# A change to a kernel

A Trainium2 kernel in Tile for eight cores. Each change is traced through the code before it is run; then its result is given, and at the end why.

## The inputs

From the reference program:

~~~python
D_MODEL = 1024
BATCH = 1
SEQ = 1024
DEPTH = 1
PLE_DIM = 256
D_MIX = D_MODEL
GDN_HEADS = 4
GDN_DK = 128
GDN_DV = 128
GDN_QK_W = GDN_HEADS * GDN_DK
GDN_V_W = GDN_HEADS * GDN_DV
GDN_CONV = 4
GDN_CHUNK = 64
CONF_CH = D_MIX - GDN_V_W
CONF_WIDTH = 31
N_GROUPS = 8
EXPERTS_PER_GROUP = 8
N_EXPERTS = N_GROUPS * EXPERTS_PER_GROUP
TOP_K = 2
D_EXPERT = 256
MOE_BLOCK = 128
EPS = 1e-6
IN_COLS = 2 * GDN_QK_W + 2 * GDN_V_W + 2 * GDN_HEADS + 2 * CONF_CH
kernel_name = 'hybrid_gdn_conformer_hmoe_block'
_drawn_inputs = setup_float32
def setup_float32(seed: int = 0) -> dict:
    key = jax.random.key(0)
    ks = jax.random.split(key, 24)
    f32 = jnp.float32
    def nrm(k, shape, scale):
        return jax.random.normal(k, shape, f32) * scale
    def gain(k, shape):
        return 1.0 + 0.05 * jax.random.normal(k, shape, f32)
    dt = jnp.exp(jax.random.uniform(ks[5], (DEPTH, GDN_HEADS), f32, np.log(1e-3), np.log(1e-1)))
    return {
        'x': nrm(ks[0], (BATCH, SEQ, D_MODEL), 1.0),
        'p': nrm(ks[1], (DEPTH, BATCH, SEQ, PLE_DIM), 1.0),
        'g_mix': gain(ks[2], (DEPTH, D_MODEL)),
        'w_in': nrm(ks[3], (DEPTH, D_MODEL, IN_COLS), D_MODEL ** -0.5),
        'w_conv_qkv': nrm(ks[4], (DEPTH, GDN_CONV, 2 * GDN_QK_W + GDN_V_W), GDN_CONV ** -0.5),
        'a_log': jnp.log(jax.random.uniform(ks[6], (DEPTH, GDN_HEADS), f32, 1.0, 16.0)),
        'dt_bias': dt + jnp.log(-jnp.expm1(-dt)),
        'g_gdn_out': gain(ks[7], (DEPTH, GDN_DV)),
        'b_glu': nrm(ks[8], (DEPTH, 2 * CONF_CH), 0.02),
        'w_conv_dw': nrm(ks[9], (DEPTH, CONF_WIDTH, CONF_CH), CONF_WIDTH ** -0.5),
        'b_conv_dw': nrm(ks[10], (DEPTH, CONF_CH), 0.02),
        'ln_conv_g': gain(ks[11], (DEPTH, CONF_CH)),
        'ln_conv_b': nrm(ks[12], (DEPTH, CONF_CH), 0.02),
        'w_out': nrm(ks[13], (DEPTH, D_MIX, D_MODEL), D_MIX ** -0.5),
        'g_moe': gain(ks[14], (DEPTH, D_MODEL)),
        'w_group_router': nrm(ks[15], (DEPTH, D_MODEL, N_GROUPS), D_MODEL ** -0.5),
        'w_expert_router': nrm(ks[16], (DEPTH, D_MODEL, N_EXPERTS), D_MODEL ** -0.5),
        'w_up': nrm(ks[17], (DEPTH, N_EXPERTS, D_MODEL, 2 * D_EXPERT), D_MODEL ** -0.5),
        'w_down': nrm(ks[18], (DEPTH, N_EXPERTS, D_EXPERT, D_MODEL), D_EXPERT ** -0.5),
        'g_ple': gain(ks[19], (DEPTH, D_MODEL)),
        'w_ple_gate': nrm(ks[20], (DEPTH, D_MODEL, D_MODEL), D_MODEL ** -0.5),
        'w_ple_proj': nrm(ks[21], (DEPTH, PLE_DIM, D_MODEL), PLE_DIM ** -0.5),
        'g_final': gain(ks[22], (D_MODEL,)),
    }
def setup_float32(seed=0):
    import zlib
    import numpy as np
    out = dict(_drawn_inputs(seed))
    spreads = {}
    factors = {'b_glu': 3.714, 'ln_conv_b': 4.496, 'g_ple': 6.908}
    for name, (base, spread) in spreads.items():
        noise = np.random.default_rng([zlib.crc32(name.encode()), seed]).standard_normal(out[name].shape)
        drawn = base * np.exp(spread * noise) if base else spread * noise
        out[name] = __import__('jax').numpy.asarray(drawn.astype(out[name].dtype))
    for name, factor in factors.items():
        out[name] = (out[name] * factor).astype(out[name].dtype)
    return out
def setup_inputs():
    return {k: jnp.asarray(v).astype(jnp.bfloat16) for k, v in setup_float32(0).items()}
~~~

## The kernel

This version passes the check below. Parts that the changes do not touch are left out, as marked.

~~~python
import math
import concourse.bass as bass
from concourse import mybir
from concourse.masks import make_identity
from concourse.libnrt import PhysicalAddress, get_dma_mask_from_physical, logical_to_physical_core_id
A = mybir.AluOpType
F = mybir.ActivationFunctionType
X = mybir.AxisListType
f32 = mybir.dt.float32
bf = mybir.dt.bfloat16
u32 = mybir.dt.uint32
ALL = [list(range(8))]
EPS = 1e-6
CAP = 16
def input_shard_spec():
    h4 = ("core_a", "core_b")
    return {
        "w_conv_dw": (None, None, h4),
        "b_conv_dw": (None, h4),
    }
def kernel(tc, ins, outs):
    nc = tc.nc
    out = outs[0]
    V, S, G, T = nc.vector, nc.scalar, nc.gpsimd, nc.tensor
# ... lines 25 to 34 left out
    with P0c as P0, PSc as PS:
        def ps(tag="ps"):
            return PS.tile([128, 512], f32, name=tag, tag=tag, bufs=5 if tag == "ps" else 3)
        def psb(tag="ps"):
            return PS.tile([128, 1024], bf, name=tag + "b", tag=tag, bufs=5 if tag == "ps" else 3)
        def a2a(o, i, pat="R P S F -> S P R F", rep=False):
            with tc.collective(replica_groups=ALL, shared_outs=[o], sems=1) as cc:
                (recv,) = cc.sems
                if rep:
                    inc = cc.remote_dma_broadcast_einops(o, i, remote_sem=recv, repeat=pat)
                else:
                    inc = cc.remote_dma_broadcast_einops(o, i, remote_sem=recv, rearrange=pat)
                cc.wait_inc(recv, inc, acquire=[o])
        t = lambda n, s, d=bf: P0.tile(s, d, name=n)
        wpp = t("wpp", [128, 2, 1024])
# ... lines 50 to 54 left out
        mixc = t("mixc", [128, 8, 64])
        mixg = t("mixg", [128, 8, 64])
        ident = t("ident", [128, 128])
        vT = t("vT", [128, 24], f32)
# ... lines 59 to 65 left out
        mhalf = t("mhalf", [128, 8], f32)
        phalf = t("phalf", [128, 8], f32)
        ones = t("ones", [128, 128])
# ... lines 69 to 71 left out
        P1 = P1c.__enter__()
        q1 = lambda n, s, d=bf: P1.tile(s, d, name=n)
        f2 = lambda n: P1.tile([128, 512], f32, name=n, tag="f2", bufs=4)
        PEc = tc.sbuf_pool(name="pe", bufs=1, side="right")
        PE_ = PEc.__enter__()
        qe = lambda n, s, d=bf: PE_.tile(s, d, name=n)
        wo = q1("wo", [128, 8, 1024])
        xm = PE_.tile([128, 4, 1024], bf, name="xm", tag="xmdw")
        xh = qe("xh", [32, 1024])
        wi = qe("wi", [128, 6, 8, 128])
# ... lines 82 to 92 left out
        cols = [512, 0, 1024, 2056, 2568, 1536]
        def ldw(b):
            nc.sync.dma_start(out=wi[:, b, :, :], in_=wik[:, :, bass.ds(hd * 128 + cols[b], 128)])
        S.dma_start(out=vA[0:8, :], in_=ins["g_mix"][0].rearrange("(k p) -> k p", p=128))
        for i in range(4):
            nc.sync.dma_start(out=xm[:, i, :], in_=x[bass.ds(j * 512 + 128 * i, 128), :])
        S.dma_start(out=wba[:], in_=wik[:, :, 2048:2056])
        S.dma_start(out=al4[:], in_=ins["a_log"][:, :].broadcast_to([128, 4]))
        S.dma_start(out=dt4[:], in_=ins["dt_bias"][:, :].broadcast_to([128, 4]))
# ... lines 102 to 127 left out
        nc.sync.dma_start(out=wo[:], in_=ins["w_out"][0].rearrange("(k p) c -> p k c", p=128))
        def ldu(e):
            nc.sync.dma_start(out=wu[:, e], in_=wup[bass.ds(pid * 64 + 8 * e, 8)].rearrange("k p c -> p k c"))
        def sel(o, pat, op, base, cm, fill=0.0):
            G.affine_select(o, o, pattern=pat, compare_op=op, fill=fill, base=base, channel_multiplier=cm)
        S.preload_act_table_set("natural_log_exp_and_others")
# ... lines 134 to 143 left out
        onef = q1("onef", [128, 128], f32)
# ... lines 145 to 153 left out
        pv = psb("pf")
        T.transpose(pv[:, 0:8], vA[0:8, :], ident[0:8, 0:8])
        V.tensor_copy(gA[:, 0:8], pv[:, 0:8])
        n1 = qe("n1", [128, 8, 544])
        jk_ = lambda: P1.tile([128, 1024], bf, name="junk", tag="f2", bufs=4)
        def tr_x(src, P, c0, w):
            pt = psb()
            for k in range(8):
                T.transpose(pt[:, k * 128 : k * 128 + w], src[:, k * 128 : k * 128 + 128], ident[0:P, 0:P])
            V.tensor_tensor(
                n1[:, :, c0 : c0 + w],
                pt[:].rearrange("p (k t) -> p k t", k=8)[:, :, 0:w],
                gA[:, 0:8].unsqueeze(2).broadcast_to([128, 8, w]),
                A.mult,
            )
# ... lines 169 to 173 left out
        pba = ps("pf")
# ... lines 175 to 187 left out
        R = qe("R", [128, 544], f32)
        pR = ps("pf")
        for i in range(4):
            T.matmul(pR[:, 128 * i : 128 * i + 128], lhsT=onef[:], rhs=dR[:, i, :], start=True, stop=True)
        pRh = ps("pf")
# ... lines 193 to 217 left out
        pvq = psb("pf")
# ... lines 219 to 237 left out
        oc = q1("oc", [128, 128])
# ... lines 239 to 247 left out
        vt = q1("vt", [128, 512])
        def proj(b):
            for hf in (1, 0):
                c = slice(272 * hf, 272 * hf + 272)
                pp_ = ps("pf" if b else "ps")
                for k in range(8):
                    T.matmul(pp_[:, 0:272], lhsT=wi[:, b, k, :], rhs=n1[:, k, c], start=(k == 0), stop=(k == 7))
                V.tensor_tensor(raw[:, b, c], pp_[:, 0:272], R[:, c], A.mult)
        def conv4(b):
            pc = ps("pf" if b else "ps")
            db = [1, 0, 2][b]
            for i in range(4):
                T.matmul(pc[:], lhsT=dq[:, 3 * i + db, :], rhs=raw[:, b, 29 + i : 29 + i + 512], start=(i == 0), stop=(i == 3))
            th = f2("th")
            S.activation(th[:], pc[:], F.Tanh, scale=0.5)
            dst = vt[:] if b == 2 else kq[:, b, :]
            V.scalar_tensor_tensor(dst, th[:], 1.0, pc[:], A.add, A.mult)
# ... lines 265 to 275 left out
        S.activation(ay, ay, F.Exp, scale=-1.0)
# ... lines 277 to 280 left out
        gt = gt_[:].rearrange("p (i c) -> p i c", i=4)
        for i in range(4):
            V.tensor_scalar(gt[:, i, :], tri[:], g[:, i : i + 1], None, A.mult)
        pg = ps("pf")
# ... lines 285 to 288 left out
        eg = sc[:, 24:40]
# ... lines 290 to 295 left out
        Dm = q1("Dm", [128, 512], f32)
# ... lines 297 to 301 left out
        kT, qT = kq[:, 0, :], kq[:, 1, :]
        k2 = P1.tile([128, 512], bf, name="k2", tag="kq2")
# ... lines 304 to 307 left out
        sk, br2, sq, ngc = sc[:, 40:44], sc[:, 44:48], sc[:, 48:52], sc[:, 52:56]
# ... lines 309 to 313 left out
        LT = q1("LT", [128, 4, 128])
        qkT = q1("qkT", [128, 4, 128])
        Dm3 = Dm[:].rearrange("p (i c) -> p i c", i=4)
        Tm = q1("Tm", [128, 4, 128])
        Um = q1("Um", [128, 4, 128])
# ... lines 319 to 355 left out
        vk = q1("vk", [128, 4, 256])
        kd = q1("kd", [128, 2, 4, 128])
# ... lines 358 to 374 left out
        dg = q1("dg", [128, 8, 128])
        G.tensor_tensor(dg[:], ident[:].unsqueeze(1).broadcast_to([128, 8, 128]), eg[:, 8:16].unsqueeze(2).broadcast_to([128, 8, 128]), A.mult)
        pvb = psb("pf")
# ... lines 378 to 386 left out
        bcv, ggo, bu, bgh = vB2[:, 0:1], vB2[:, 1:2], vB2[:, 2:3], vB2[:, 3:4]
        dwu = PE_.tile([128, 4096], bf, name="dwu", tag="xmdw")
        dw2 = dwu[:, 0:2048].rearrange("p (b g c) -> p b g c", b=2, g=16)
        u2 = dwu[:, 2048:3136].rearrange("p (b t) -> p b t", b=2)
        for hf in range(2):
            G.tensor_tensor(
                dwu[:, 1024 * hf : 1024 * hf + 1024].rearrange("p (a c) -> p a c", a=16),
                sel4[:].unsqueeze(1).broadcast_to([128, 16, 64]),
                vCT[:, 16 * hf : 16 * hf + 16].unsqueeze(2).broadcast_to([128, 16, 64]),
                A.mult,
            )
        G.memset(u2[64:128, :, 543:544], 0.0)
        fz = lambda n: P1.tile([128, 512], f32, name=n, tag="fz", bufs=3)
        u = qe("u", [128, 544])
        for hf in range(2):
            c = slice(272 * hf, 272 * hf + 272)
            pgt = ps("pf")
            for k in range(8):
                T.matmul(pgt[:, 0:272], lhsT=wi[:, 4, k, :], rhs=n1[:, k, c], start=(k == 0), stop=(k == 7))
            tg = fz("tg")
            V.tensor_tensor(tg[:, 0:272], pgt[:, 0:272], R[:, c], A.mult)
            S.activation(tg[:, 0:272], tg[:, 0:272], F.Tanh, scale=0.5, bias=bgh)
            pu = ps("pf")
            for k in range(8):
                T.matmul(pu[:, 0:272], lhsT=wi[:, 3, k, :], rhs=n1[:, k, c], start=(k == 0), stop=(k == 7))
            tu = fz("tu")
            V.tensor_tensor(tu[:, 0:272], pu[:, 0:272], R[:, c], A.mult)
            V.tensor_scalar(tu[:, 0:272], tu[:, 0:272], bu, None, A.add)
            V.scalar_tensor_tensor(u[:, c], tg[:, 0:272], 1.0, tu[:, 0:272], A.add, A.mult)
        V.tensor_scalar(u[:, 0:32], u[:, 0:32], jcol[:], None, A.mult)
        for b in range(2):
            V.tensor_copy(u2[0:64, b, 2:544], u[64 * b : 64 * b + 64, 2:544])
            V.tensor_copy(u2[64:128, b, 2:543], u[64 * b : 64 * b + 64, 3:544])
        wu = t("wu", [128, 8, 8, 512])
        wd = [None]
        def ldu(e):
            nc.sync.dma_start(out=wu[:, e], in_=wup[bass.ds(pid * 64 + 8 * e, 8)].rearrange("k p c -> p k c"))
        def ldd(e):
            nc.sync.dma_start(out=wd[0][:, e], in_=wdn[bass.ds(pid * 16 + 2 * e, 2)].rearrange("k p c -> p k c"))
        def ldue(es, src):
            for e in es:
                V.tensor_copy(wu[0:1, e, 0, 0:1], src)
            for e in es:
                ldu(e)
        V.tensor_copy(gmr[0:1, 0:1], u[0:1, 543:544])
        nc.sync.dma_start(out=gmr[:], in_=ins["g_moe"][:, :].broadcast_to([128, 1024]))
        ldue([0], u[0:1, 543:544])
        cT = q1("cT", [128, 8, 64])
        pcv = ps("pf")
        for g_ in range(16):
            for b in range(2):
                T.matmul(pcv[64 * b : 64 * b + 64, :], lhsT=dw2[:, b, g_, :], rhs=u2[:, b, 2 + 2 * g_ : 514 + 2 * g_], start=(g_ == 0), stop=(g_ == 15), tile_position=(0, 64 * b))
        S.activation(cT[:].rearrange("p a b -> p (a b)"), pcv[:], F.Identity, bias=bcv, scale=0.5)
        a2a(mixc[:], cT[:])
        ldue([1, 2], mixc[0:1, 0, 0:1])
        uw = q1("uw", [128, 4, 256])
        AT = q1("AT", [128, 2, 4, 128])
        for gp in range(2):
            for i in (2 * gp, 2 * gp + 1):
                pU = ps()
                T.matmul(pU[:, 0:256], lhsT=Um[:, i, :], rhs=vk[:, i, :], start=True, stop=True)
                if i % 2:
                    S.activation(uw[:, i, :], pU[:, 0:256], F.Copy, scale=br2[:, i : i + 1])
                else:
                    V.tensor_scalar(uw[:, i, :], pU[:, 0:256], br2[:, i : i + 1], None, A.mult)
            for h in range(2):
                rr = slice(64 * h, 64 * h + 64)
                pA = ps()
                T.matmul(pA[:, 0:256], lhsT=ident[:], rhs=dg[:, 4 * h + 2 * gp : 4 * h + 2 * gp + 2, :], start=True, stop=False, skip_group_check=True)
                for m in range(2):
                    i = 2 * gp + m
                    T.matmul(pA[:, 128 * m : 128 * m + 128], lhsT=uw[:, i, 128:256], rhs=kd[:, h, i, :], start=False, stop=(m == 1), skip_group_check=True)
                if h:
                    V.tensor_copy(AT[:, h, 2 * gp : 2 * gp + 2, :].rearrange("p i c -> p (i c)"), pA[:, 0:256])
                else:
                    S.activation(AT[:, h, 2 * gp : 2 * gp + 2, :].rearrange("p i c -> p (i c)"), pA[:, 0:256], F.Copy)
        Xf = q1("Xf", [128, 9, 128])
        Xp = q1("Xp", [128, 9, 128])
        V.memset(Xp[:, 0, :], 0.0)
        V.tensor_copy(Xf[:, 0, :], ident[:])
        for n in range(8):
            i, h = n // 2, n % 2
            rr = slice(64 * h, 64 * h + 64)
            pX2 = ps()
            T.matmul(pX2[:, 0:128], lhsT=kd[:, h, i, :], rhs=uw[:, i, 0:128], start=True, stop=(n == 0))
            if n:
                T.matmul(pX2[:, 0:128], lhsT=AT[:, h, i, :], rhs=Xp[:, n, :], start=False, stop=True)
            V.tensor_copy(Xp[:, n + 1, :], pX2[:, 0:128])
            if n < 7:
                pX1 = ps()
                T.matmul(pX1[:, 0:128], lhsT=AT[:, h, i, :], rhs=Xf[:, n, :], start=True, stop=True)
                S.activation(Xf[:, n + 1, :], pX1[:, 0:128], F.Copy)
        Sall = q1("Sall", [128, 8, 128])
        ex = tc.collective(replica_groups=ALL, shared_outs=[Sall[:], mixg[:]], sems=2)
        cc = ex.__enter__()
        inc0 = cc.remote_dma_broadcast_einops(Sall[:], Xp[:, 8, :], remote_sem=cc.sems[0], repeat="R P F -> S P R F")
        cc.wait_inc(cc.sems[0], inc0, acquire=[Sall[:]])
        ldue([3], Sall[0:1, 0, 0:1])
        proj(1)
        conv4(1)
        pGq = ps()
        for i in range(4):
            T.matmul(pGq[:, 128 * i : 128 * i + 128], lhsT=kT[:, 128 * i : 128 * i + 128], rhs=qT[:, 128 * i : 128 * i + 128], start=True, stop=True)
        V.tensor_tensor(qkT[:].rearrange("p i c -> p (i c)"), pGq[:], Dm[:], A.mult)
        pE = ps("pf")
        for i in range(4):
            T.matmul(pE[:, 128 * i : 128 * i + 128], lhsT=onef[:], rhs=gt[:, i, :], start=True, stop=True)
        egb = q1("egb", [128, 512])
        S.activation(egb[:], pE[:], F.Exp)
        Qd = q1("Qd", [128, 512])
        V.tensor_tensor(Qd[:], qT, egb[:], A.mult)
        Qe = q1("Qe", [128, 512])
        pQ = ps()
        for i in range(4):
            T.matmul(pQ[:, 128 * i : 128 * i + 128], lhsT=uw[:, i, 128:256], rhs=qkT[:, i, :], start=True, stop=True)
        V.tensor_tensor(Qe[:], Qd[:], pQ[:], A.add)
        pY = ps()
        for n in range(8):
            T.matmul(pY[:, 64 * n : 64 * n + 64], lhsT=Xf[:, n, :], rhs=Qe[:, 64 * n : 64 * n + 64], start=True, stop=True)
        Yt = q1("Yt", [128, 512])
        S.activation(Yt[:], pY[:], F.Copy)
        po_ = ps()
        for i in range(4):
            T.matmul(po_[:, 128 * i : 128 * i + 128], lhsT=uw[:, i, 0:128], rhs=qkT[:, i, :], start=(i == 0), stop=False, skip_group_check=True)
        for n in range(8):
            T.matmul(po_[:, 64 * n : 64 * n + 64], lhsT=Xp[:, n, :], rhs=Qe[:, 64 * n : 64 * n + 64], start=False, stop=False, skip_group_check=True)
        zs = q1("zs", [128, 512])
        pz = ps("pf")
        for k in range(8):
            T.matmul(pz[:], lhsT=wi[:, 5, k, :], rhs=n1[:, k, 32:544], start=(k == 0), stop=(k == 7))
        zr = fz("zr")
        V.tensor_tensor(zr[:], pz[:], R[:, 32:544], A.mult)
        tz = fz("tz")
        S.activation(tz[:], zr[:], F.Tanh, scale=0.5)
        V.tensor_scalar(zr[:], zr[:], ggo, None, A.mult)
        V.scalar_tensor_tensor(zs[:], tz[:], 1.0, zr[:], A.add, A.mult)
        q2 = P1.tile([128, 512], bf, name="q2", tag="kq2")
        V.scalar_tensor_tensor(q2[:], qT, 16.0 * 128.0 * EPS, qT, A.mult, A.mult)
        c2 = P1.tile([128, 512], bf, name="c2", tag="c2yg")
        mc = mixc[:].rearrange("p a b -> p (a b)")
        V.tensor_tensor(c2[:], mc, mc, A.mult)
        pS = ps("pf")
        for h in range(4):
            T.matmul(pS[:, 0:128], lhsT=oc[:], rhs=mc[:, 128 * h : 128 * h + 128], start=(h == 0), stop=(h == 3))
        for a, src in ((0, mc), (1, c2[:])):
            for h in range(4):
                T.matmul(pS[:, 128 + a : 129 + a], lhsT=src[:, 128 * h : 128 * h + 128], rhs=oc[:, 0:1], start=(h == 0), stop=(h == 3))
        lt_ = P1.tile([128, 512], f32, name="lt", tag="fz", bufs=3)
        mu = lt_[:, 0:128]
        V.tensor_copy(lt_[:, 0:130], pS[:, 0:130])
        v1, v2 = lt_[:, 130:131], lt_[:, 131:132]
        V.tensor_tensor(v1, lt_[:, 128:129], lt_[:, 128:129], A.mult)
        V.tensor_tensor(v1, lt_[:, 129:130], v1, A.subtract)
        V.tensor_scalar(v1, v1, 0.0, EPS, A.max, A.add)
        G.tensor_tensor(v1, v1, mhalf[:, 0:1], A.pow)
        dl = lt_[:, 256:384]
        V.tensor_scalar(dl, ident[:], v1, None, A.mult)
        cnb_ = P1.tile([128, 512], f32, name="cnb", tag="fz", bufs=3)
        cnb = cnb_[:].rearrange("p (i c) -> p i c", i=4)
        pS2 = ps("pf")
        T.matmul(pS2[:, 0:128], lhsT=onef[:], rhs=dl, start=True, stop=True)
        cn_ = P1.tile([128, 512], f32, name="cn", tag="fz", bufs=3)
        cn = cn_[:].rearrange("p (i c) -> p i c", i=4)
        V.tensor_tensor(cn, mc.rearrange("p (h c) -> p h c", h=4), mu.unsqueeze(1).broadcast_to([128, 4, 128]), A.subtract)
        for h in range(4):
            V.tensor_scalar(cn[:, h, :], cn[:, h, :], vT[:, 16 + h : 17 + h], None, A.mult)
        V.tensor_tensor(cn, cn, pS2[:, 0:128].unsqueeze(1).broadcast_to([128, 4, 128]), A.mult)
        tl_ = P1.tile([128, 512], f32, name="tl", tag="f2", bufs=4)
        tl = tl_[:].rearrange("p (i c) -> p i c", i=4)
        yc = q1("yc", [128, 4, 128])
        for h in range(4):
            S.activation(tl[:, h, :], cn[:, h, :], F.Tanh, bias=vT[:, 20 + h : 21 + h])
            V.tensor_scalar(cnb[:, h, :], cn[:, h, :], vT[:, 20 + h : 21 + h], None, A.add)
        for h in range(4):
            V.scalar_tensor_tensor(yc[:, h, :], tl[:, h, :], 1.0, cnb[:, h, :], A.add, A.mult)
        tc.keep_in_program_order(S.preload_act_table_set("natural_log_exp_and_others"))
        Sin = q1("Sin", [128, 128])
        o2 = q1("o2", [128, 512])
        oz = q1("oz", [128, 512])
        fr = f2("fr")
        frb = q1("frb", [128, 512])
        yg = P1.tile([128, 8, 64], bf, name="yg", tag="c2yg")
        with tc.manual_schedule(engines={mybir.EngineType.PE}):
            pM = ps()
            T.matmul(pM[:], lhsT=ones[:], rhs=q2[:], start=True, stop=False)
            V.tensor_scalar(Sin[:], Sall[:, bass.ds(vsl, 1), :].rearrange("p a b -> p (a b)"), jcol[:], None, A.mult)
            T.matmul(po_[:], lhsT=Sin[:], rhs=Yt[:], start=False, stop=True, skip_group_check=True)
            S.activation(o2[:], po_[:], F.Square)
            V.tensor_tensor(oz[:], po_[:], zs[:], A.mult)
            T.matmul(pM[:], lhsT=o128[:], rhs=o2[:], start=False, stop=True)
            S.activation(fr[:], pM[:], F.Ln, bias=eps2c[:])
            frb_i = S.activation(frb[:], fr[:], F.Exp, scale=-0.5)
            yg_i = V.tensor_tensor(yg[:].rearrange("p a b -> p (a b)"), oz[:], frb[:], A.mult)
            inc1 = cc.remote_dma_broadcast_einops(mixg[:], yg[:], remote_sem=cc.sems[1], rearrange="R P S F -> S P R F")
        cc.wait_inc(cc.sems[1], inc1, acquire=[mixg[:]])
        ex.__exit__(None, None, None)
        PEc.__exit__(None, None, None)
        PWc = tc.sbuf_pool(name="pw", bufs=1, side="right", reuse_waits="tile")
        PW = PWc.__enter__()
        wd[0] = PW.tile([128, 8, 2, 1024], bf, name="wd")
        V.tensor_copy(wd[0][0:1, 0:4, 0, 0:1], mixg[0:1, 0:4, 0:1])
        V.tensor_copy(wu[0:1, 4:6, 0, 0:1], mixg[0:1, 0:2, 0:1])
        for l, e in ((ldd, 0), (ldd, 1), (ldu, 4), (ldd, 2), (ldd, 3), (ldu, 5)):
# ... lines 590 to 592 left out
        for k in range(2):
            T.transpose(ptp[:, 128 * k : 128 * k + 128], po[:, 128 * k : 128 * k + 128], ident[:])
        if True:
            V.tensor_copy(pT[:].rearrange("p a b -> p (a b)"), ptp[:, 0:256])
        for n in range(2):
# ... lines 598 to 600 left out
            if True:
                S.activation(pph[:, 512 * n : 512 * n + 512], pz2[:], F.Copy, scale=0.5)
        phs = [ps("pf"), ps("pf")]
        for n in range(2):
            T.matmul(phs[n][:], lhsT=ident[:], rhs=xo[:, 512 * n : 512 * n + 512], start=True, stop=False)
            for h in range(4):
                T.matmul(phs[n][:], lhsT=yc[:, h, :], rhs=wo[:, 4 + h, 512 * n : 512 * n + 512], start=False, stop=False)
        for n in range(2):
            for h in range(4):
                T.matmul(phs[n][:], lhsT=mixg[:, 2 * h : 2 * h + 2, :], rhs=wo[:, h, 512 * n : 512 * n + 512], start=False, stop=(h == 3))
        P1c.__exit__(None, None, None)
        with tc.sbuf_pool(name="p2", bufs=1, reuse_waits="tile") as P2:
            q2_ = lambda n, s, d=bf: P2.tile(s, d, name=n)
            st = q2_("st", [128, 24], f32)
            jk = q2_("jk", [128, 512])
            hb = P2.tile([128, 1024], bf, name="hb", tag="hb")
            hT = P2.tile([128, 8, 128], bf, name="hT", tag="hT")
            def tr_h(src, dst, gv):
                for hf in range(2):
                    pt = psb()
                    for kk in range(4):
                        k = 4 * hf + kk
                        T.transpose(pt[:, 128 * kk : 128 * kk + 128], src[:, 128 * k : 128 * k + 128], ident[:])
                    if hf:
                        V.tensor_tensor(dst[:, 4:8, :], pt[:, 0:512].rearrange("p (k t) -> p k t", k=4), gv[:, 4:8].unsqueeze(2).broadcast_to([128, 4, 128]), A.mult)
                    else:
                        for k in range(4):
                            S.activation(dst[:, k, :], pt[:, 128 * k : 128 * k + 128], F.Copy, scale=gv[:, k : k + 1])
            rst_ = st[:, 2:3]
            xr = P2.tile([128, 1024], bf, name="xr", tag="xrof")
# ... lines 631 to 640 left out
            O = q2_("O", [128, 4, 8, 2, 16])
            def build_O(q):
                src = ps_[:].rearrange("p (c i) -> p c i", c=8)[:, :, 2 * q : 2 * q + 2]
                for ii in range(2):
                    r = V.tensor_tensor(O[:, q, :, ii, :], src[:, :, ii].unsqueeze(2).broadcast_to([128, 8, 16]), iob[:].unsqueeze(1).broadcast_to([128, 8, 16]), A.is_equal)
                return r
# ... lines 647 to 667 left out
            with tc.high_priority():
# ... lines 669 to 677 left out
                V.tensor_copy(fi[:, 2:4], i8[:, 8:10])
                V.scalar_tensor_tensor(fi[:, 4:6], fi[:, 0:1].broadcast_to([128, 2]), 8.0, fi[:, 2:4], A.mult, A.add)
                V.tensor_tensor(M12[:], iot[:].unsqueeze(1).broadcast_to([128, 2, 64]), fi[:, 4:6].unsqueeze(2).broadcast_to([128, 2, 64]), A.is_equal)
                for a in range(2):
                    T.matmul(pp2[:, 0:64], lhsT=ut[:], rhs=M12[:, a, :], start=(a == 0), stop=(a == 1))
# ... lines 683 to 686 left out
            with tc.collective(replica_groups=ALL, shared_outs=[r[:] for r in Xr], sems=4) as cc:
                incs = []
                for q in range(4):
                    Xs = P2.tile([128, 8, 8, 32], bf, name="Xs%d" % q, tag="xs", bufs=4)
                    for kp in range(4):
# ... lines 692 to 695 left out
                        dsti = Xs[:, :, 2 * kp : 2 * kp + 2, :].rearrange("p c k f -> p k c f")
                        src = pd[:].rearrange("p (k c f) -> p k c f", k=2, c=8)
                        if kp % 2:
                            S.activation(dsti, src, F.Copy)
                        else:
                            V.tensor_copy(dsti, src)
                    if q < 3:
                        build_O(q + 1)
                    incs.append(cc.remote_dma_broadcast_einops(Xr[q][:].rearrange("p r k f -> p r (k f)"), Xs[:].rearrange("p r k f -> p r (k f)"), remote_sem=cc.sems[q], rearrange="R P S F -> S P R F"))
                for q in range(4):
                    cc.wait_inc(cc.sems[q], incs[q], acquire=[Xr[q][:]])
            mreg.__exit__(None, None, None)
            wpg = [q2_("wpg%d" % a, [128, 4, 1024]) for a in range(2)]
            late = Xr[3][0:1, 0, 0, 0:1]
            for o in (wu[0:1, 6, 0, 0:1], wu[0:1, 7, 0, 0:1]) + tuple(wd[0][0:1, e, 0, 0:1] for e in range(4, 8)):
                G.tensor_copy(o, late)
            for l, e in ((ldd, 4), (ldd, 5), (ldu, 6), (ldd, 6), (ldu, 7), (ldd, 7)):
                l(e)
            pc2 = [ps("pf"), ps("pf")]
            Yps, Yrs, acts = {}, {}, {}
            def up(e):
                xq, io = Xr[e // 2], (e % 2) * 16
                pu = ps()
                for m in (0, 1, 2, 3):
                    for k in range(8):
                        T.matmul(pu[:, 128 * m : 128 * m + 128], lhsT=wu[:, e, k, 128 * m : 128 * m + 128], rhs=xq[:, :, k, io : io + 16], start=(k == 0), stop=(k == 7))
                ta = P2.tile([128, 256], f32, name="ta", tag="ta", bufs=2)
                S.activation(ta[:], pu[:, 0:256], F.Tanh, scale=0.5)
                V.scalar_tensor_tensor(ta[:], ta[:], 1.0, pu[:, 0:256], A.add, A.mult)
                act = P2.tile([128, 2, 128], bf, name="act", tag="act", bufs=2)
                V.tensor_tensor(act[:].rearrange("p a b -> p (a b)"), ta[:], pu[:, 256:512], A.mult)
                acts[e] = act
            def down(e):
                pc, ee = divmod(e, 2)
                if ee == 0:
                    Yps[pc] = P2.tile([128, 2, 1024], bf, name="Yp", tag="xs", bufs=4)
                    Yrs[pc] = P2.tile([128, 2, 1024], bf, name="Yr", tag="yr", bufs=3)
                Yp, act = Yps[pc], acts[e]
                for n in range(2):
                    py = ps()
                    for k in range(2):
                        T.matmul(py[:], lhsT=act[:, k, :], rhs=wd[0][:, e, k, 512 * n : 512 * n + 512], start=(k == 0), stop=(k == 1))
                    if n:
                        S.activation(Yp[:, ee, 512 * n : 512 * n + 512], py[:], F.Copy)
                    else:
                        V.tensor_copy(Yp[:, ee, 512 * n : 512 * n + 512], py[:])
                if pc == 3:
                    a2a(Yrs[pc][:, ee, :], Yp[:, ee, :], "R (S p) d -> S (R p) d")
                elif ee == 1:
                    a2a(Yrs[pc][:], Yp[:], "R (S p) i d -> S (R p) i d")
                    if pc < 2:
                        late = Yrs[pc][0:1, 0, 0:1]
                        G.tensor_copy(wpg[pc][0:1, 0, 0:1], late)
                        nc.sync.dma_start(out=wpg[pc][:], in_=ins["w_ple_gate"][0].rearrange("(k p) c -> p k c", p=128)[:, 4 * pc : 4 * pc + 4, :])
                        if pc == 1:
                            G.tensor_copy(gfin[0:1, 0:1], late)
                            nc.sync.dma_start(out=gfin[:], in_=ins["g_final"][:].unsqueeze(0).broadcast_to([128, 1024]))
            def comb(pc):
                for n in range(2):
                    for ee in range(2):
                        e = 2 * pc + ee
                        T.matmul(pc2[n][:], lhsT=Gm[:, e, :], rhs=Yrs[pc][:, ee, 512 * n : 512 * n + 512], start=(e == 0), stop=(e == 7))
            def overflow():
                nmax = nc.values_load(cmi[0:1, 0:1], min_val=0, max_val=256)
                with tc.If(nmax > CAP):
                    wuF = [P2.tile([128, 4, 512], bf, name="wuF%d" % a, tag="xs", bufs=4) for a in range(2)]
                    wdF = P2.tile([128, 2, 1024], bf, name="wdF", tag="xs", bufs=4)
                    wx = P2.tile([128, 2048], bf, name="wx", tag="xs", bufs=4)
                    xT = wx[:, 0:1024].rearrange("p (k t) -> p k t", k=8)
                    aF = wx[:, 1024:1280].rearrange("p (k t) -> p k t", k=2)
                    tF = P2.tile([128, 256], f32, name="tF", tag="ta", bufs=2)
                    fo = P2.tile([128, 256], f32, name="fo", tag="ta", bufs=2)
# ... lines 768 to 810 left out
            def gates():
                pct = ps("pf")
# ... lines 813 to 830 left out
                OG = P2.tile([128, 8, 8, 16], bf, name="OG", tag="hb2")
# ... lines 832 to 842 left out
            pwm2 = ps("pf")
# ... lines 844 to 860 left out
            hb2 = P2.tile([128, 1024], bf, name="hb2", tag="hb2")
            hT2 = P2.tile([128, 8, 128], bf, name="hT2", tag="hT")
# ... lines 863 to 872 left out
            pwm3 = ps("pf")
# ... lines 874 to 879 left out
            tq = P2.tile([128, 1024], bf, name="tq", tag="hb")
# ... lines 881 to 893 left out
            of = P2.tile([128, 1024], bf, name="of", tag="xrof")
            oa = [P2.tile([128, 8, 256], bf, name="oa%d" % n, tag="xs", bufs=4) for n in range(4)]
            with tc.collective(replica_groups=ALL, shared_outs=[o[:] for o in oa], sems=4) as cc:
# ... lines 897 to 899 left out
                for arm in tc.SwitchCoreId([mybir.EngineType.Pool]):
# ... lines 901 to 909 left out
                    if rank == 0:
                        for n in range(4):
                            cc.wait_inc(cc.sems[n], sum(m.bit_count() for m in masks), acquire=[oa[n][:]])
            with tc.If(pid == 0):
                for n in range(4):
# ... lines 915 to 920 left out
~~~

## The check

Each version is built for the chip and then run in the instruction-level simulator with its race detector on. The run must end, and the outputs must be finite and agree with the reference within bounds. A version can fail by a data race, a semaphore race, a deadlock, NaN or inf, wrong values, a read of memory that it has not written, or a refusal by the build. The simulator fills memory that was never written with NaN and refuses most reads of bytes that still belong to an earlier tile. Tile gives a tile its slot at its first write; tiles of one tag take their slots in the order in which the code first writes them, while other ready work may be reordered; a deadlock over slots is found when the kernel is built. The race detector takes semaphore waits and drains, with what follows from them, as order. Queue order serves between TensorE's matmuls and transposes, except in the row-tile case below; on another engine it does not order a compute instruction's write after an earlier compute instruction's read, whatever the distance. It also counts as data races, when nothing orders them, two engines on one PSUM bank and 32-partition quadrant, reads included; two matmuls from different row tiles of one tiling mode into one bank and quadrant; and two Pool instructions in which different Q7 cores both read or both write the same 16 partitions, the cores being counted from each operand's start partition. A wait on an engine's compute instruction covers its earlier compute instructions. Most reads of SBUF or PSUM bytes last written under another tensor's name are refused, padding included.

## Change 1, to the kernel above

~~~diff
--- before.py
+++ after.py
@@ -425,168 +425,184 @@
             nc.sync.dma_start(out=wd[0][:, e], in_=wdn[bass.ds(pid * 16 + 2 * e, 2)].rearrange("k p c -> p k c"))
         def ldue(es, src):
             for e in es:
-                V.tensor_copy(wu[0:1, e, 0, 0:1], src)
+                G.tensor_copy(wu[0:1, e, 0, 0:1], src)
             for e in es:
                 ldu(e)
         V.tensor_copy(gmr[0:1, 0:1], u[0:1, 543:544])
         nc.sync.dma_start(out=gmr[:], in_=ins["g_moe"][:, :].broadcast_to([128, 1024]))
-        ldue([0], u[0:1, 543:544])
+        ldue([0, 1], u[0:1, 543:544])
+        dE = P1.tile([128, 4, 128], bf, name="dE", tag="kq2")
+        G.tensor_tensor(dE[:], ident[:].unsqueeze(1).broadcast_to([128, 4, 128]), eg[:, 0:4].unsqueeze(2).broadcast_to([128, 4, 128]), A.mult)
+        proj(1)
+        conv4(1)
         cT = q1("cT", [128, 8, 64])
-        pcv = ps("pf")
-        for g_ in range(16):
-            for b in range(2):
-                T.matmul(pcv[64 * b : 64 * b + 64, :], lhsT=dw2[:, b, g_, :], rhs=u2[:, b, 2 + 2 * g_ : 514 + 2 * g_], start=(g_ == 0), stop=(g_ == 15), tile_position=(0, 64 * b))
-        S.activation(cT[:].rearrange("p a b -> p (a b)"), pcv[:], F.Identity, bias=bcv, scale=0.5)
-        a2a(mixc[:], cT[:])
-        ldue([1, 2], mixc[0:1, 0, 0:1])
         uw = q1("uw", [128, 4, 256])
         AT = q1("AT", [128, 2, 4, 128])
-        for gp in range(2):
-            for i in (2 * gp, 2 * gp + 1):
-                pU = ps()
-                T.matmul(pU[:, 0:256], lhsT=Um[:, i, :], rhs=vk[:, i, :], start=True, stop=True)
-                if i % 2:
-                    S.activation(uw[:, i, :], pU[:, 0:256], F.Copy, scale=br2[:, i : i + 1])
-                else:
-                    V.tensor_scalar(uw[:, i, :], pU[:, 0:256], br2[:, i : i + 1], None, A.mult)
-            for h in range(2):
-                rr = slice(64 * h, 64 * h + 64)
-                pA = ps()
-                T.matmul(pA[:, 0:256], lhsT=ident[:], rhs=dg[:, 4 * h + 2 * gp : 4 * h + 2 * gp + 2, :], start=True, stop=False, skip_group_check=True)
-                for m in range(2):
-                    i = 2 * gp + m
-                    T.matmul(pA[:, 128 * m : 128 * m + 128], lhsT=uw[:, i, 128:256], rhs=kd[:, h, i, :], start=False, stop=(m == 1), skip_group_check=True)
-                if h:
-                    V.tensor_copy(AT[:, h, 2 * gp : 2 * gp + 2, :].rearrange("p i c -> p (i c)"), pA[:, 0:256])
-                else:
-                    S.activation(AT[:, h, 2 * gp : 2 * gp + 2, :].rearrange("p i c -> p (i c)"), pA[:, 0:256], F.Copy)
-        Xf = q1("Xf", [128, 9, 128])
+        Xf = q1("Xf", [128, 8, 128])
         Xp = q1("Xp", [128, 9, 128])
-        V.memset(Xp[:, 0, :], 0.0)
-        V.tensor_copy(Xf[:, 0, :], ident[:])
-        for n in range(8):
-            i, h = n // 2, n % 2
-            rr = slice(64 * h, 64 * h + 64)
-            pX2 = ps()
-            T.matmul(pX2[:, 0:128], lhsT=kd[:, h, i, :], rhs=uw[:, i, 0:128], start=True, stop=(n == 0))
-            if n:
-                T.matmul(pX2[:, 0:128], lhsT=AT[:, h, i, :], rhs=Xp[:, n, :], start=False, stop=True)
-            V.tensor_copy(Xp[:, n + 1, :], pX2[:, 0:128])
-            if n < 7:
-                pX1 = ps()
-                T.matmul(pX1[:, 0:128], lhsT=AT[:, h, i, :], rhs=Xf[:, n, :], start=True, stop=True)
-                S.activation(Xf[:, n + 1, :], pX1[:, 0:128], F.Copy)
         Sall = q1("Sall", [128, 8, 128])
-        ex = tc.collective(replica_groups=ALL, shared_outs=[Sall[:], mixg[:]], sems=2)
-        cc = ex.__enter__()
-        inc0 = cc.remote_dma_broadcast_einops(Sall[:], Xp[:, 8, :], remote_sem=cc.sems[0], repeat="R P F -> S P R F")
-        cc.wait_inc(cc.sems[0], inc0, acquire=[Sall[:]])
-        ldue([3], Sall[0:1, 0, 0:1])
-        proj(1)
-        conv4(1)
-        pGq = ps()
-        for i in range(4):
-            T.matmul(pGq[:, 128 * i : 128 * i + 128], lhsT=kT[:, 128 * i : 128 * i + 128], rhs=qT[:, 128 * i : 128 * i + 128], start=True, stop=True)
-        V.tensor_tensor(qkT[:].rearrange("p i c -> p (i c)"), pGq[:], Dm[:], A.mult)
-        pE = ps("pf")
-        for i in range(4):
-            T.matmul(pE[:, 128 * i : 128 * i + 128], lhsT=onef[:], rhs=gt[:, i, :], start=True, stop=True)
-        egb = q1("egb", [128, 512])
-        S.activation(egb[:], pE[:], F.Exp)
         Qd = q1("Qd", [128, 512])
-        V.tensor_tensor(Qd[:], qT, egb[:], A.mult)
         Qe = q1("Qe", [128, 512])
-        pQ = ps()
-        for i in range(4):
-            T.matmul(pQ[:, 128 * i : 128 * i + 128], lhsT=uw[:, i, 128:256], rhs=qkT[:, i, :], start=True, stop=True)
-        V.tensor_tensor(Qe[:], Qd[:], pQ[:], A.add)
-        pY = ps()
-        for n in range(8):
-            T.matmul(pY[:, 64 * n : 64 * n + 64], lhsT=Xf[:, n, :], rhs=Qe[:, 64 * n : 64 * n + 64], start=True, stop=True)
         Yt = q1("Yt", [128, 512])
-        S.activation(Yt[:], pY[:], F.Copy)
-        po_ = ps()
-        for i in range(4):
-            T.matmul(po_[:, 128 * i : 128 * i + 128], lhsT=uw[:, i, 0:128], rhs=qkT[:, i, :], start=(i == 0), stop=False, skip_group_check=True)
-        for n in range(8):
-            T.matmul(po_[:, 64 * n : 64 * n + 64], lhsT=Xp[:, n, :], rhs=Qe[:, 64 * n : 64 * n + 64], start=False, stop=False, skip_group_check=True)
         zs = q1("zs", [128, 512])
-        pz = ps("pf")
-        for k in range(8):
-            T.matmul(pz[:], lhsT=wi[:, 5, k, :], rhs=n1[:, k, 32:544], start=(k == 0), stop=(k == 7))
-        zr = fz("zr")
-        V.tensor_tensor(zr[:], pz[:], R[:, 32:544], A.mult)
-        tz = fz("tz")
-        S.activation(tz[:], zr[:], F.Tanh, scale=0.5)
-        V.tensor_scalar(zr[:], zr[:], ggo, None, A.mult)
-        V.scalar_tensor_tensor(zs[:], tz[:], 1.0, zr[:], A.add, A.mult)
-        q2 = P1.tile([128, 512], bf, name="q2", tag="kq2")
-        V.scalar_tensor_tensor(q2[:], qT, 16.0 * 128.0 * EPS, qT, A.mult, A.mult)
-        c2 = P1.tile([128, 512], bf, name="c2", tag="c2yg")
-        mc = mixc[:].rearrange("p a b -> p (a b)")
-        V.tensor_tensor(c2[:], mc, mc, A.mult)
-        pS = ps("pf")
-        for h in range(4):
-            T.matmul(pS[:, 0:128], lhsT=oc[:], rhs=mc[:, 128 * h : 128 * h + 128], start=(h == 0), stop=(h == 3))
-        for a, src in ((0, mc), (1, c2[:])):
-            for h in range(4):
-                T.matmul(pS[:, 128 + a : 129 + a], lhsT=src[:, 128 * h : 128 * h + 128], rhs=oc[:, 0:1], start=(h == 0), stop=(h == 3))
-        lt_ = P1.tile([128, 512], f32, name="lt", tag="fz", bufs=3)
-        mu = lt_[:, 0:128]
-        V.tensor_copy(lt_[:, 0:130], pS[:, 0:130])
-        v1, v2 = lt_[:, 130:131], lt_[:, 131:132]
-        V.tensor_tensor(v1, lt_[:, 128:129], lt_[:, 128:129], A.mult)
-        V.tensor_tensor(v1, lt_[:, 129:130], v1, A.subtract)
-        V.tensor_scalar(v1, v1, 0.0, EPS, A.max, A.add)
-        G.tensor_tensor(v1, v1, mhalf[:, 0:1], A.pow)
-        dl = lt_[:, 256:384]
-        V.tensor_scalar(dl, ident[:], v1, None, A.mult)
-        cnb_ = P1.tile([128, 512], f32, name="cnb", tag="fz", bufs=3)
-        cnb = cnb_[:].rearrange("p (i c) -> p i c", i=4)
-        pS2 = ps("pf")
-        T.matmul(pS2[:, 0:128], lhsT=onef[:], rhs=dl, start=True, stop=True)
-        cn_ = P1.tile([128, 512], f32, name="cn", tag="fz", bufs=3)
-        cn = cn_[:].rearrange("p (i c) -> p i c", i=4)
-        V.tensor_tensor(cn, mc.rearrange("p (h c) -> p h c", h=4), mu.unsqueeze(1).broadcast_to([128, 4, 128]), A.subtract)
-        for h in range(4):
-            V.tensor_scalar(cn[:, h, :], cn[:, h, :], vT[:, 16 + h : 17 + h], None, A.mult)
-        V.tensor_tensor(cn, cn, pS2[:, 0:128].unsqueeze(1).broadcast_to([128, 4, 128]), A.mult)
-        tl_ = P1.tile([128, 512], f32, name="tl", tag="f2", bufs=4)
-        tl = tl_[:].rearrange("p (i c) -> p i c", i=4)
-        yc = q1("yc", [128, 4, 128])
-        for h in range(4):
-            S.activation(tl[:, h, :], cn[:, h, :], F.Tanh, bias=vT[:, 20 + h : 21 + h])
-            V.tensor_scalar(cnb[:, h, :], cn[:, h, :], vT[:, 20 + h : 21 + h], None, A.add)
-        for h in range(4):
-            V.scalar_tensor_tensor(yc[:, h, :], tl[:, h, :], 1.0, cnb[:, h, :], A.add, A.mult)
-        tc.keep_in_program_order(S.preload_act_table_set("natural_log_exp_and_others"))
         Sin = q1("Sin", [128, 128])
         o2 = q1("o2", [128, 512])
         oz = q1("oz", [128, 512])
-        fr = f2("fr")
         frb = q1("frb", [128, 512])
-        yg = P1.tile([128, 8, 64], bf, name="yg", tag="c2yg")
-        with tc.manual_schedule(engines={mybir.EngineType.PE}):
+        V.tensor_copy(Xf[:, 0, :], ident[:])
+        q2 = P1.tile([128, 512], bf, name="q2", tag="kq2")
+        exc = tc.collective(replica_groups=ALL, shared_outs=[Sall[:], mixc[:], mixg[:]], sems=3)
+        cc = exc.__enter__()
+        with tc.manual_schedule(engines={mybir.EngineType.PE, mybir.EngineType.DVE, mybir.EngineType.Activation}):
+            def mk_uw(gp):
+                for i in (2 * gp, 2 * gp + 1):
+                    pU = ps()
+                    T.matmul(pU[:, 0:256], lhsT=Um[:, i, :], rhs=vk[:, i, :], start=True, stop=True)
+                    if i % 2:
+                        S.activation(uw[:, i, :], pU[:, 0:256], F.Copy, scale=br2[:, i : i + 1])
+                    else:
+                        V.tensor_scalar(uw[:, i, :], pU[:, 0:256], br2[:, i : i + 1], None, A.mult)
+            def mk_AT(gp):
+                for h in range(2):
+                    pA = ps()
+                    T.matmul(pA[:, 0:256], lhsT=ident[:], rhs=dg[:, 4 * h + 2 * gp : 4 * h + 2 * gp + 2, :], start=True, stop=False, skip_group_check=True)
+                    for m in range(2):
+                        i = 2 * gp + m
+                        T.matmul(pA[:, 128 * m : 128 * m + 128], lhsT=uw[:, i, 128:256], rhs=kd[:, h, i, :], start=False, stop=(m == 1), skip_group_check=True)
+                    dst = AT[:, h, 2 * gp : 2 * gp + 2, :].rearrange("p i c -> p (i c)")
+                    if h:
+                        V.tensor_copy(dst, pA[:, 0:256])
+                    else:
+                        S.activation(dst, pA[:, 0:256], F.Copy)
+            pcv = ps("pf")
+            def taps(lo, hi):
+                for g_ in range(lo, hi):
+                    for b in range(2):
+                        T.matmul(pcv[64 * b : 64 * b + 64, :], lhsT=dw2[:, b, g_, :], rhs=u2[:, b, 2 + 2 * g_ : 514 + 2 * g_], start=(g_ == 0), stop=(g_ == 15), tile_position=(0, 64 * b))
+            TAP = [0, 2, 4, 7, 9, 12, 14, 16]
+            pks = {}
+            def kdm(n):
+                i, h = n // 2, n % 2
+                pks[n] = ps()
+                T.matmul(pks[n][:, 0:128], lhsT=kd[:, h, i, :], rhs=uw[:, i, 0:128], start=True, stop=(n == 0))
+            def xfm(n):
+                i, h = n // 2, n % 2
+                pX1 = ps()
+                T.matmul(pX1[:, 0:128], lhsT=AT[:, h, i, :], rhs=Xf[:, n, :], start=True, stop=True)
+                V.tensor_copy(Xf[:, n + 1, :], pX1[:, 0:128])
+            mk_uw(0)
+            kdm(0)
+            S.activation(Xp[:, 1, :], pks[0][:, 0:128], F.Copy)
+            mk_uw(1)
+            mk_AT(0)
+            kdm(1)
+            mk_AT(1)
+            pE = ps("pf")
+            T.matmul(pE[:], lhsT=ones[:], rhs=dE[:].rearrange("p i c -> p (i c)"), start=True, stop=True)
+            for n in range(1, 8):
+                i, h = n // 2, n % 2
+                T.matmul(pks[n][:, 0:128], lhsT=AT[:, h, i, :], rhs=Xp[:, n, :], start=False, stop=True)
+                S.activation(Xp[:, n + 1, :], pks[n][:, 0:128], F.Copy)
+                if n < 7:
+                    kdm(n + 1)
+                xfm(n - 1)
+                if n == 1:
+                    pGq = ps("pf")
+                    for i in range(4):
+                        T.matmul(pGq[:, 128 * i : 128 * i + 128], lhsT=kT[:, 128 * i : 128 * i + 128], rhs=qT[:, 128 * i : 128 * i + 128], start=True, stop=True)
+                    V.tensor_tensor(qkT[:].rearrange("p i c -> p (i c)"), pGq[:], Dm[:], A.mult)
+                if n == 2:
+                    V.tensor_tensor(Qd[:], qT, pE[:], A.mult)
+                if n == 3:
+                    pQ = ps("pf")
+                    for i in range(4):
+                        T.matmul(pQ[:, 128 * i : 128 * i + 128], lhsT=uw[:, i, 128:256], rhs=qkT[:, i, :], start=True, stop=True)
+                    V.tensor_tensor(Qe[:], Qd[:], pQ[:], A.add)
+                taps(TAP[n - 1], TAP[n])
+            inc0 = cc.remote_dma_broadcast_einops(Sall[:], Xp[:, 8, :], remote_sem=cc.sems[0], repeat="R P F -> S P R F")
+            S.activation(cT[:].rearrange("p a b -> p (a b)"), pcv[:], F.Identity, bias=bcv, scale=0.5)
+            inc2 = cc.remote_dma_broadcast_einops(mixc[:], cT[:], remote_sem=cc.sems[1], rearrange="R P S F -> S P R F")
+            cc.wait_inc(cc.sems[0], inc0, acquire=[Sall[:]])
+            pY = ps()
+            for n in range(8):
+                T.matmul(pY[:, 64 * n : 64 * n + 64], lhsT=Xf[:, n, :], rhs=Qe[:, 64 * n : 64 * n + 64], start=True, stop=True)
+            S.activation(Yt[:], pY[:], F.Copy)
+            pz = ps("pf")
+            for k in range(8):
+                T.matmul(pz[:], lhsT=wi[:, 5, k, :], rhs=n1[:, k, 32:544], start=(k == 0), stop=(k == 7))
+            zr = fz("zr")
+            V.tensor_tensor(zr[:], pz[:], R[:, 32:544], A.mult)
+            tz = fz("tz")
+            S.activation(tz[:], zr[:], F.Tanh, scale=0.5)
+            pl_ = S.preload_act_table_set("natural_log_exp_and_others")
+            po_ = ps()
+            for i in range(4):
+                T.matmul(po_[:, 128 * i : 128 * i + 128], lhsT=uw[:, i, 0:128], rhs=qkT[:, i, :], start=(i == 0), stop=False, skip_group_check=True)
+            for n in range(8):
+                T.matmul(po_[:, 64 * n : 64 * n + 64], lhsT=Xp[:, n, :], rhs=Qe[:, 64 * n : 64 * n + 64], start=False, stop=False, skip_group_check=True)
+            V.scalar_tensor_tensor(q2[:], qT, 16.0 * 128.0 * EPS, qT, A.mult, A.mult)
             pM = ps()
             T.matmul(pM[:], lhsT=ones[:], rhs=q2[:], start=True, stop=False)
+            V.tensor_scalar(zr[:], zr[:], ggo, None, A.mult)
             V.tensor_scalar(Sin[:], Sall[:, bass.ds(vsl, 1), :].rearrange("p a b -> p (a b)"), jcol[:], None, A.mult)
+            V.scalar_tensor_tensor(zs[:], tz[:], 1.0, zr[:], A.add, A.mult)
             T.matmul(po_[:], lhsT=Sin[:], rhs=Yt[:], start=False, stop=True, skip_group_check=True)
             S.activation(o2[:], po_[:], F.Square)
             V.tensor_tensor(oz[:], po_[:], zs[:], A.mult)
             T.matmul(pM[:], lhsT=o128[:], rhs=o2[:], start=False, stop=True)
+            fr = f2("fr")
             S.activation(fr[:], pM[:], F.Ln, bias=eps2c[:])
-            frb_i = S.activation(frb[:], fr[:], F.Exp, scale=-0.5)
-            yg_i = V.tensor_tensor(yg[:].rearrange("p a b -> p (a b)"), oz[:], frb[:], A.mult)
-            inc1 = cc.remote_dma_broadcast_einops(mixg[:], yg[:], remote_sem=cc.sems[1], rearrange="R P S F -> S P R F")
-        cc.wait_inc(cc.sems[1], inc1, acquire=[mixg[:]])
-        ex.__exit__(None, None, None)
+            S.activation(frb[:], fr[:], F.Exp, scale=-0.5)
+            yg = q1("yg", [128, 8, 64])
+            V.tensor_tensor(yg[:].rearrange("p a b -> p (a b)"), oz[:], frb[:], A.mult)
+            inc1 = cc.remote_dma_broadcast_einops(mixg[:], yg[:], remote_sem=cc.sems[2], rearrange="R P S F -> S P R F")
+            cc.wait_inc(cc.sems[1], inc2, acquire=[mixc[:]])
+            cc.wait_inc(cc.sems[2], inc1, acquire=[mixg[:]])
+            c2 = q1("c2", [128, 512])
+            mc = mixc[:].rearrange("p a b -> p (a b)")
+            V.tensor_tensor(c2[:], mc, mc, A.mult)
+            pS = ps("pf")
+            for h in range(4):
+                T.matmul(pS[:, 0:128], lhsT=oc[:], rhs=mc[:, 128 * h : 128 * h + 128], start=(h == 0), stop=(h == 3))
+            for a, src in ((0, mc), (1, c2[:])):
+                for h in range(4):
+                    T.matmul(pS[:, 128 + a : 129 + a], lhsT=src[:, 128 * h : 128 * h + 128], rhs=oc[:, 0:1], start=(h == 0), stop=(h == 3))
+            lt_ = P1.tile([128, 512], f32, name="lt", tag="fz", bufs=3)
+            mu = lt_[:, 0:128]
+            V.tensor_copy(lt_[:, 0:130], pS[:, 0:130])
+            v1, v2 = lt_[:, 130:131], lt_[:, 131:132]
+            V.tensor_tensor(v1, lt_[:, 128:129], lt_[:, 128:129], A.mult)
+            V.tensor_tensor(v1, lt_[:, 129:130], v1, A.subtract)
+            V.tensor_scalar(v1, v1, 0.0, EPS, A.max, A.add)
+            G.tensor_tensor(v1, v1, mhalf[:, 0:1], A.pow)
+            dl = lt_[:, 256:384]
+            V.tensor_scalar(dl, ident[:], v1, None, A.mult)
+            cnb_ = P1.tile([128, 512], f32, name="cnb", tag="fz", bufs=3)
+            cnb = cnb_[:].rearrange("p (i c) -> p i c", i=4)
+            pS2 = ps("pf")
+            T.matmul(pS2[:, 0:128], lhsT=onef[:], rhs=dl, start=True, stop=True)
+            cn_ = P1.tile([128, 512], f32, name="cn", tag="fz", bufs=3)
+            cn = cn_[:].rearrange("p (i c) -> p i c", i=4)
+            V.tensor_tensor(cn, mc.rearrange("p (h c) -> p h c", h=4), mu.unsqueeze(1).broadcast_to([128, 4, 128]), A.subtract)
+            for h in range(4):
+                V.tensor_scalar(cn[:, h, :], cn[:, h, :], vT[:, 16 + h : 17 + h], None, A.mult)
+            V.tensor_tensor(cn, cn, pS2[:, 0:128].unsqueeze(1).broadcast_to([128, 4, 128]), A.mult)
+            tl_ = P1.tile([128, 512], f32, name="tl", tag="f2", bufs=4)
+            tl = tl_[:].rearrange("p (i c) -> p i c", i=4)
+            yc = q1("yc", [128, 4, 128])
+            for h in range(4):
+                S.activation(tl[:, h, :], cn[:, h, :], F.Tanh, bias=vT[:, 20 + h : 21 + h])
+                V.tensor_scalar(cnb[:, h, :], cn[:, h, :], vT[:, 20 + h : 21 + h], None, A.add)
+            for h in range(4):
+                V.scalar_tensor_tensor(yc[:, h, :], tl[:, h, :], 1.0, cnb[:, h, :], A.add, A.mult)
+        exc.__exit__(None, None, None)
         PEc.__exit__(None, None, None)
         PWc = tc.sbuf_pool(name="pw", bufs=1, side="right", reuse_waits="tile")
         PW = PWc.__enter__()
         wd[0] = PW.tile([128, 8, 2, 1024], bf, name="wd")
-        V.tensor_copy(wd[0][0:1, 0:4, 0, 0:1], mixg[0:1, 0:4, 0:1])
-        V.tensor_copy(wu[0:1, 4:6, 0, 0:1], mixg[0:1, 0:2, 0:1])
-        for l, e in ((ldd, 0), (ldd, 1), (ldu, 4), (ldd, 2), (ldd, 3), (ldu, 5)):
+        G.tensor_copy(wd[0][0:1, 0:4, 0, 0:1], mixg[0:1, 0:4, 0:1])
+        G.tensor_copy(wu[0:1, 2:5, 0, 0:1], mixg[0:1, 0:3, 0:1])
+        for l, e in ((ldd, 0), (ldd, 1), (ldu, 2), (ldd, 2), (ldu, 3), (ldd, 3), (ldu, 4)):
             l(e)
         pT = q1("pT", [128, 2, 128])
         ptp = psb()
@@ -707,9 +723,9 @@
             mreg.__exit__(None, None, None)
             wpg = [q2_("wpg%d" % a, [128, 4, 1024]) for a in range(2)]
             late = Xr[3][0:1, 0, 0, 0:1]
-            for o in (wu[0:1, 6, 0, 0:1], wu[0:1, 7, 0, 0:1]) + tuple(wd[0][0:1, e, 0, 0:1] for e in range(4, 8)):
+            for o in tuple(wu[0:1, e, 0, 0:1] for e in range(5, 8)) + tuple(wd[0][0:1, e, 0, 0:1] for e in range(4, 8)):
                 G.tensor_copy(o, late)
-            for l, e in ((ldd, 4), (ldd, 5), (ldu, 6), (ldd, 6), (ldu, 7), (ldd, 7)):
+            for l, e in ((ldd, 4), (ldu, 5), (ldd, 5), (ldu, 6), (ldd, 6), (ldu, 7), (ldd, 7)):
                 l(e)
             pc2 = [ps("pf"), ps("pf")]
             Yps, Yrs, acts = {}, {}, {}
~~~

### Trace

1. The diff in order.
- `ldue`: the token copy into `wu` moves from `V` to `G`.
- `ldue([0, 1], u[0:1, 543:544])` replaces `ldue([0], ...)`; the calls for 1, 2 and 3 go.
- New `dE` [128,4,128] bf16, tag `kq2`, written by `G`; `proj(1)` and `conv4(1)` move up.
- `Xf` shrinks from 9 to 8 blocks; `V.memset(Xp[:, 0, :], 0.0)` goes; `egb` goes; tag `c2yg` becomes two tiles, `c2` and `yg`.
- Two collectives become one, `exc`, with three semaphores and outputs `Sall`, `mixc`, `mixg`.
- A manual schedule fixes PE, DVE and Activation order; chunk scan, conv taps (`pcv`, tag `pf`), `pks[n]` and `pX1` (tag `ps`) interleave; `pE` is now ones times `dE`.
- The `mixc` normalisation now stands below both later waits in the code.
- Weight tokens: `G` writes `wd` 0:4 and `wu` 2:5; the late list covers `wu` 5, 6, 7 and `wd` 4 to 7.

2. Token copies on Pool. `G.tensor_copy(wu[0:1, e, 0, 0:1], src)` is SBUF to SBUF, so Pool may run it. For e = 0 and 1 the source is `u[0:1, 543:544]`, written by `u[:, c]` with hf = 1 (columns 272 to 543). The DMA `ldu(e)` overwrites the token, a write after write that Tile tracks. Are all experts loaded? `ldu` covers 0, 1; then 2, 3, 4; then 5, 6, 7. `ldd` covers 0 to 3, then 4 to 7. The shapes agree: `wu[0:1, 2:5, 0, 0:1]` is [1,3,1], as is `mixg[0:1, 0:3, 0:1]`. Eight of each closes it.

3. `dE` and the tag `kq2`. First writes come in the order `k2`, `dE`, `q2`. `dE` has one reader, `T.matmul(pE[:], lhsT=ones[:], ...)`, before the loop. `q2` is first written by `V.scalar_tensor_tensor(q2[:], qT, ...)`, after the loop. Even with one slot, could that form a cycle? The pE matmul depends on nothing after it in PE order, so `q2` waits only on earlier work. The value of `eg[:, 0:4]` comes from lines left out; the column-broadcast algebra agrees with the old Exp if these are exponentials of the running sum of `g`.

4. The `pf` slots, three. Order of first writes: `pE`, `pGq` (n = 1), `pcv` (`taps(0, 2)`, n = 1), `pQ` (n = 3), `pz`. At n = 1 three are live. `pGq` is read by `V.tensor_tensor(qkT...)` at n = 1 and `pE` by `Qd` at n = 2. So `pQ` at n = 3 finds a slot, while `pcv` stays held until `cT`. `pz`, `pS` and `pS2` follow with earlier ones released. Nothing here waits on a later instruction.

5. The `ps` slots, five. Counted as if the slots went round in turn: `pU` 0 and 1, `pks[0]` 2, `pU` 3 and 4, `pA` 0 and 1, `pks[1]` 2 after its reader `Xp[:, 1, :]`, `pA` 3 and 4, `pks[2]` 0, `pX1` 1. At n = 1 the live ones are `pks[1]`, then `pks[2]` and a `pX1`. At n = 4, `pks[4]`, `pks[5]` and `pX1`; at n = 7 there is no `kdm(8)`. Then `pY`, `po_` and `pM`. Five suffice.

6. Accumulation in `pks[n]`. `kdm(n)` has start=True; one iteration later the AT matmul adds with start=False. Does another group's start clear its bits in between? By the Trainium skill's PSUM page, a first matmul clears bits in its own 2 KiB bank only, and each live tile has its own bank. The conv taps use column tiles (0, 0) and (0, 64), the same row tile in both cases, on disjoint quadrants, each with its own start at g_ = 0. `TAP` runs 0, 2, 4, 7, 9, 12, 14, 16, so n = 1 gives 0:2, n = 4 gives 7:9 and n = 7 gives 14:16: all sixteen.

7. `Xf` bounds. `xfm(n - 1)` for n = 1 reads `Xf[:, 0, :]` (copied from `ident`) and writes block 1; n = 4 writes block 4; n = 7 runs `xfm(6)` and writes block 7. Eight blocks are exact. `pY` reads 0 to 7, each of them written.

8. `Xp` bounds and writers. Blocks written: `Xp[:, 1, :]` from `pks[0]`; then `S.activation(Xp[:, n + 1, :], ...)` for n = 1 to 7, that is blocks 2 to 8. Who writes block 0? The only writer was `V.memset(Xp[:, 0, :], 0.0)`, which is deleted, and no `+` line puts it back. Who reads block 0? The scan reads `Xp[:, n, :]` from n = 1, so it never does. The output group does: `for n in range(8): T.matmul(po_[:, 64 * n : 64 * n + 64], lhsT=Xp[:, n, :], rhs=Qe[:, 64 * n : 64 * n + 64], start=False, ...)`. At n = 0 the stationary operand is `Xp[:, 0, :]`, 128 by 128 bf16, 256 bytes per partition that nothing has written under that name. At n = 3 it is block 3, written; at n = 7 block 7, written. Only the first trip fails.

9. What follows from step 8. `Xp` is a tile of its own from `q1`, named `Xp`, so no earlier tile of its own tag supplies the zeros. Bytes never written hold NaN; for this matmul, bytes left by some other tile are a refused read. In the NaN case the product enters columns 0 to 63 of `po_`, then `o2`, `oz` and `yg` on every core, and `mixg` on core 0. Either way the first fault is this read, met on each core and on every schedule.

10. Collective. `inc0` and `inc2` are issued before the wait on `sems[0]`; `inc1` is issued after `po_` has used `Sin`. Each core sends the two things that its peers wait for first without needing a receive, and each semaphore has one stream. No cross-core cycle shows. `Sin` reads `Sall` after the acquiring wait; `c2` and `mc` read `mixc` after `wait_inc(cc.sems[1], ...)`; the Pool tokens read `mixg` after `wait_inc(cc.sems[2], ...)`.

11. DVE and Activation order. Each `V` and `S` line in the block needs only results of lines above it. On Activation, `preload_act_table_set` sits after the `tz` Tanh and before `Square`, `Ln` and `Exp`. The `fz` first writes are `zr`, `tz`, `lt`, `cn`, `cnb` on three slots; `zr` and `tz` free at `zs`, above `lt`. In space, `egb` (1024 bytes) and one `Xf` block (256) go, while splitting `c2yg` adds 1024, so the pool does not grow.

12. Weighing. The slots, semaphores, shapes and token loads close. One fault stands and it is certain: the n = 0 matmul into `po_` takes `Xp[:, 0, :]`, whose only writer was removed. The forecast is a read of memory never written, which might be reported as the NaN that it carries into `po_`.

Verdict before the run: it reads memory that it has not written, or goes out of bounds (chance of passing: 3 in 100).

### Result

The version read memory that it had not written, or went out of bounds.

~~~text
concourse.bass_interp.WorkerFailure: Worker process crashed during simulation: 1 (exit code 1), 2 (exit code 1), 3 (exit code 1), 4 (exit code 1), 5 (exit code 1), 6 (exit code 1), 7 (exit code 1), 8 (exit code 1)
Worker 1 raised RuntimeError: Attempt to read data for sbuf tensor Xp_775 (id: 96) accessed memory that's uninitialized
(The other workers' errors are in this exception's `raised`, and on stderr.)
~~~

## Trying a fix

Step 8 found it: `Xp_775` is the tile `Xp`, whose block 0 lost its memset; all eight workers crash and worker 1 names the unwritten read. The zero block adds nothing to `po_`, so starting that loop at 1 removes the read and keeps the memset out.

~~~diff
--- before.py
+++ after.py
@@ -539,5 +539,5 @@
             for i in range(4):
                 T.matmul(po_[:, 128 * i : 128 * i + 128], lhsT=uw[:, i, 0:128], rhs=qkT[:, i, :], start=(i == 0), stop=False, skip_group_check=True)
-            for n in range(8):
+            for n in range(1, 8):
                 T.matmul(po_[:, 64 * n : 64 * n + 64], lhsT=Xp[:, n, :], rhs=Qe[:, 64 * n : 64 * n + 64], start=False, stop=False, skip_group_check=True)
             V.scalar_tensor_tensor(q2[:], qT, 16.0 * 128.0 * EPS, qT, A.mult, A.mult)
~~~

Blocks 1 to 7 of `Xp` are all written before this loop. Columns 0 to 63 of `po_` still receive the `uw` product and the `Sin` product, and the skipped term was zero, so the values stand. No slot, tile or semaphore changes. The crash came in the middle of the block, so the later exchange and normalisation may hide a race, and `eg[:, 0:4]` rests on left-out lines; a pass is likely. Chance of passing: 84 in 100.

The patched version passed the check.

The patched version passed in the simulator and was not run on a chip. The patch cures the fault: nothing now reads block 0 of `Xp`, and the skipped product was zero before the change. No overlap and no part of the change is given up; block 0 only stays allocated, 256 bytes per partition, unused. The forecast left `eg[:, 0:4]` to left-out lines; the pass bears those values out within the check's bounds. The code shows no other place to mend.

## Why change 1 failed

The rule is the check's own: a version can fail by a read of memory that it has not written, and such a read by a matmul is refused. In the kernel before the change, `V.memset(Xp[:, 0, :], 0.0)` protected the n = 0 matmul into `po_`, the only reader of block 0; the old scan skipped that block by `if n:`.

A chip would be harmed too (not run): by the code, the TensorE would multiply whatever bytes lie there into columns 0 to 63 of `po_`, finite garbage or NaN, unless they happened to be zero.

The trace in hindsight. The forecast before the run was right. Step 8 decided it, by listing the writers of `Xp` (blocks 1 to 8) against its readers. The NaN path of step 9 was not reached, since the read itself was refused, which also settles the "might be reported as the NaN" of step 12. Step 3 left the contents of `eg[:, 0:4]` to left-out lines; the patched version keeps `dE` and passes, which settles that for the simulator. The pass likewise bears out the slot counts of steps 4 and 5 and the collective in step 10 there. No second fault showed.

To carry over. When a rewrite drops an initialising write, list every reader of those bytes that remains, not only the recurrence that was rewritten. Here the scan never read block 0, but a later loop started at index 0.
